# A change to a kernel

A Trainium2 kernel in raw Bass. Each change is traced through the code before it is run; then its result is given, and at the end why.

## The inputs

From the reference program:

~~~python
D_MODEL = 1024
BATCH = 1
SEQ = 512
DEPTH = 1
DEC_BATCH = 8
DEC_SEQ = 4
PAST_LEN = 1024
PAGE_SIZE = 128
HEAD_DIM = 64
FOX_HEADS = 8
DSW_HEADS = 8
FOX_W = FOX_HEADS * HEAD_DIM
DSW_W = DSW_HEADS * HEAD_DIM
DSW_WINDOWS = (128, 512, 2048)
DSW_DILATIONS = (1, 4, 16)
DSW_TAPS = DSW_WINDOWS[0] // DSW_DILATIONS[0] + 1
DSW_MAX_WINDOW = max(DSW_WINDOWS)
FFN_HIDDEN = ((8 * D_MODEL + 3 * 256 - 1) // (3 * 256)) * 256
Q_BLOCK = 128
ROPE_THETA = 10000.0
RMS_EPS = 1e-6
SCALE = HEAD_DIM ** -0.5
FORGET_BIAS_BASE = 2.0
IN_SIZES = (FOX_W, FOX_W, FOX_W, FOX_HEADS, DSW_W, DSW_W, DSW_W, D_MODEL, D_MODEL)
IN_COLS = sum(IN_SIZES)
kernel_name = "fox_dilated_window_hybrid_step"
_drawn_inputs = setup_inputs
def setup_inputs(seed: int = 0) -> dict:
    key = jax.random.key(seed)
    ks = iter(jax.random.split(key, 32))
    f32 = jnp.float32
    def nrm(shape, scale=1.0):
        return scale * jax.random.normal(next(ks), shape, f32)
    n_pages = PAST_LEN // PAGE_SIZE
    n_phys = (5 * DEC_BATCH * n_pages + 3) // 4
    win = min(DSW_MAX_WINDOW, PAST_LEN)
    inp = {}
    inp["x_prompt"] = nrm((BATCH, SEQ, D_MODEL))
    inp["x_sample"] = nrm((DEC_BATCH, DEC_SEQ, D_MODEL))
    inp["cache_k_fox"] = nrm((DEPTH, n_phys, PAGE_SIZE, FOX_HEADS, HEAD_DIM))
    inp["cache_v_fox"] = nrm((DEPTH, n_phys, PAGE_SIZE, FOX_HEADS, HEAD_DIM))
    inp["cache_logf_fox"] = jax.nn.log_sigmoid(
        FORGET_BIAS_BASE + 2.0 * jax.random.uniform(next(ks), (DEPTH, n_phys, PAGE_SIZE, FOX_HEADS), f32)
        + nrm((DEPTH, n_phys, PAGE_SIZE, FOX_HEADS), 0.5))
    inp["state_k_dsw"] = nrm((DEPTH, DEC_BATCH, win, DSW_HEADS, HEAD_DIM))
    inp["state_v_dsw"] = nrm((DEPTH, DEC_BATCH, win, DSW_HEADS, HEAD_DIM))
    inp["page_table"] = jax.random.permutation(next(ks), n_phys)[:DEC_BATCH * n_pages].reshape(
        DEC_BATCH, n_pages).astype(jnp.int32)
    inp["norm1_g"] = 1.0 + nrm((DEPTH, D_MODEL), 0.02)
    inp["w_in"] = nrm((DEPTH, D_MODEL, IN_COLS), D_MODEL ** -0.5)
    inp["b_f"] = FORGET_BIAS_BASE + 2.0 * jax.random.uniform(next(ks), (DEPTH, FOX_HEADS), f32)
    inp["q_norm_fox"] = 1.0 + nrm((DEPTH, HEAD_DIM), 0.02)
    inp["k_norm_fox"] = 1.0 + nrm((DEPTH, HEAD_DIM), 0.02)
    inp["q_norm_dsw"] = 1.0 + nrm((DEPTH, HEAD_DIM), 0.02)
    inp["k_norm_dsw"] = 1.0 + nrm((DEPTH, HEAD_DIM), 0.02)
    inp["w_o_fox"] = nrm((DEPTH, FOX_W, D_MODEL), FOX_W ** -0.5)
    inp["w_o_dsw"] = nrm((DEPTH, DSW_W, D_MODEL), DSW_W ** -0.5)
    inp["w_out"] = nrm((DEPTH, D_MODEL, D_MODEL), D_MODEL ** -0.5)
    inp["norm2_g"] = 1.0 + nrm((DEPTH, D_MODEL), 0.02)
    inp["w_gate"] = nrm((DEPTH, D_MODEL, FFN_HIDDEN), D_MODEL ** -0.5)
    inp["w_up"] = nrm((DEPTH, D_MODEL, FFN_HIDDEN), D_MODEL ** -0.5)
    inp["w_down"] = nrm((DEPTH, FFN_HIDDEN, D_MODEL), FFN_HIDDEN ** -0.5)
    return inp
def setup_inputs(seed=0):
    import zlib
    import numpy as np
    out = dict(_drawn_inputs(seed))
    spreads = {}
    factors = {'cache_logf_fox': 3.939,
     'norm1_g': 2.825,
     'q_norm_fox': 8.0,
     'k_norm_fox': 2.821,
     'q_norm_dsw': 8.0,
     'k_norm_dsw': 3.01,
     'norm2_g': 3.91}
    for name, (base, spread) in spreads.items():
        noise = np.random.default_rng([zlib.crc32(name.encode()), seed]).standard_normal(out[name].shape)
        drawn = base * np.exp(spread * noise) if base else spread * noise
        out[name] = __import__('jax').numpy.asarray(drawn.astype(out[name].dtype))
    for name, factor in factors.items():
        out[name] = (out[name] * factor).astype(out[name].dtype)
    return out
~~~

## The kernel

This version passes the check below. Parts that the changes do not touch are left out, as marked.

~~~python
import concourse.bass as bass
from concourse import mybir
from contextlib import ExitStack
D, TP, DB, DS = 1024, 512, 8, 4
TS = DB * DS
T = TP + TS
HALF = T // 2
KT = D // 128
HD, H = 64, 8
W = H * HD
NPAIR = W // 128
FFN, KF = 2816, 22
PAST, PAGE = 1024, 128
NPG = PAST // PAGE
EPS = 1e-6
NEG = -1e30
PT_ = [128, 128, 128, 128, TS]
FOX, DSW = 0, 1
NCH = [NPG + 1, 6]
NALL = NCH[0] + NCH[1]
NKR = 5
KD = KF // 2
PASSES = ((0, 0), (0, 1), (1, 0))
COL_F, COL_G = 3 * W, 3 * W + H + 3 * W
BLOCKS = [W, 0, 3 * W + H + W, 3 * W + H, 2 * W, 3 * W + H + 2 * W]
C_ID, C_MEAN, C_ONE, C_TRI, C_NTRI, C_LC, C_COS, C_SIN, C_DM, C_FM = 0, 128, 256, 384, 512, 1408, 1920, 2240, 2560, 2584
C_END = 2588
def program(nc, x_prompt, x_sample, cache_k, cache_v, cache_lf, state_k, state_v, page_table, norm1_g, w_in, b_f,
# ... lines 29 to 31 left out
    ALU, ACT, AX = mybir.AluOpType, mybir.ActivationFunctionType, mybir.AxisListType
    ds = bass.ds
    ctx = ExitStack()
    with ctx:
        ctx.enter_context(nc.allow_non_contiguous_dma(reason="small parameter vectors"))
        names = set()
        def sem(name):
            return ctx.enter_context(nc.semaphore(name))
        ARENA = 53184
# ... lines 41 to 43 left out
        def shaped(v, shape):
            if len(shape) == 1:
                return v
            nm = "abcdef"[:len(shape)]
            return v.rearrange(f"p ({' '.join(nm)}) -> p {' '.join(nm)}", **{a: s for a, s in zip(nm, shape)})
        def put(shape, at=None, part=128):
            n = 1
            for s in shape:
                n *= s
            if at is None:
                at = cur[0]
                cur[0] += n + -n % 8
            assert at + n <= ARENA, (at, n)
            count[0] += 1
            return shaped(nc.alloc_sbuf_tensor_at(f"buffer{count[0]}", [part, n], f32, offset=arena_at + 4 * at)[:, :], shape)
        def put_r(name, shape, at):
            n = 1
            for s in shape:
                n *= s
            assert at + n <= ARENA, (at, n)
            t = nc.alloc_sbuf_tensor_at(name, [128, n], mybir.dt.float32r, offset=arena_at + 4 * at)
            return shaped(t[:, :], shape)
        cp = put([C_END + 4])
        ident = cp[:, C_ID:C_ID + 128]
        mean1 = cp[:, C_MEAN:C_MEAN + 128]
        ones = cp[:, C_ONE:C_ONE + 128]
        tri = cp[:, C_TRI:C_TRI + 128]
        ntri = cp[:, C_NTRI:C_NTRI + 896]
# ... lines 72 to 76 left out
        SEL = cur[0]
        sel = put([H, 128], part=8)
        onr = put([W], SEL)
# ... lines 80 to 102 left out
        Z = cur[0]
        WQ = put([2, 4, W], Z)
# ... lines 105 to 116 left out
        PP = put([2, TP], Z + 20480)
        PTs = put([2, TP], Z + 21504)
        Arow = put([2, 128], Z + 27648)
        AT = put([2, NPAIR, T], Z + 27904)
        WR = put([4, 1024], Z)
        WS = put_r("w_split", [2, 2, 1024], Z + 4096)
# ... lines 123 to 126 left out
        lfp = put([NCH[0], H], Z + 27136)
        cneg = put([NCH[0], H], Z + 27208)
        mp = put([128], Z + 27280)
        mcol = put([1], Z + 27408)
        dg = put([64], Z + 27416)
        ps_ = put([64], Z + 27480)
        ri = put([1], Z + 27544)
        KTs = put([3, W], Z + 32256)
        S1 = put([NALL, 32], Z + 33792)
# ... lines 136 to 143 left out
        WSD = put_r("wd_split", [2, 2, KD * 128], Z)
        yT = put([2, T], X2at)
        yst = put([2, 5, 128], X2at + 1088)
        bank = [ctx.enter_context(nc.psum_tensor(f"bank{i}", [128, 512], f32)) for i in range(8)]
        TB = (0, 1, 3)
# ... lines 149 to 185 left out
        vf_in, l_in, vd_in = [sem(s) for s in ("vfox_in", "lfox_in", "vdsw_in")]
        k_in = [sem(f"keys_in{s}") for s in range(NKR)]
        w_in_ = [sem(f"w_in{s}") for s in range(4)]
        wh_ok, wl_ok, prod_ps, g_ok = sem("w_hi"), sem("w_lo"), sem("product_halves"), sem("gate_copied")
        cc_ps, cc_ok = sem("sc_in_psum"), sem("sc_ready")
        kt_ps, kt_a, kt_v, ktq = sem("skT_psum"), sem("skT_act"), sem("skT_dve"), sem("skT_used")
        sc_ps, s1_ok, mp_ok, mt_ps, m_col, dg_ok, mb_ps, sub_ok, sp_ok, sum_ok, so_ps, ri_ok, on_ok, ot_ps, sat_ok = [sem("sa_" + n) for n in (
            "scores", "biased", "chunk_max", "max_T", "max", "max_diag", "max_bc", "shifted", "probs", "sums", "outputs", "recip", "rows", "rows_T", "outT")]
# ... lines 194 to 201 left out
        N_CONST = 10
        block = ctx.enter_context(nc.Block())
        @block.sync
        def _(sp):
# ... lines 206 to 216 left out
            def shift(b):
                sp.dma_start(kds_v[b, 0:PAST - DS], sk_v[b, DS:PAST]).then_inc(cpy, 16)
                sp.dma_start(vds_v[b, 0:PAST - DS], sv_v[b, DS:PAST]).then_inc(cpy, 16)
            for n in range(12):
                blk, kh = n // 2, n % 2
# ... lines 222 to 229 left out
            def pages(b, e, first):
                page = [sp.value_load(ptab[0:1, ds(b * NPG + n, 1)], min_val=0, max_val=n_phys - 1) for n in range(NPG)]
                if not first:
                    sp.wait_ge(cc_ps, b)
                sp.dma_start(lfp[0:DS, NPG, :], lfs_v[ds(b, 1)].rearrange("a g n -> (a g) n")).then_inc(l_in, 16)
                for n in range(NPG):
                    sp.dma_start(lfp[:, n, :], cl_v[ds(page[n], 1)].rearrange("a g n -> (a g) n")).then_inc(l_in, 16)
                for s in range(2):
                    if not first or b:
# ... lines 239 to 241 left out
                for ch in range(NALL):
                    if not (first and ch < NKR):
                        sp.wait_ge(kt_ps, b * NALL + ch - NKR + 1)
                    dst, inc = Kr[:, ch % NKR, :], k_in[ch % NKR]
                    if ch < NPG:
                        sp.dma_start(dst, ck_v[ds(page[ch], 1)].rearrange("a g n -> (a g) n")).then_inc(inc, 16)
                    elif ch == NPG:
                        sp.dma_start(dst[0:DS], kfs_v[ds(b, 1)].rearrange("a g n -> (a g) n")).then_inc(inc, 16)
                    elif ch < NALL - 2:
                        n = ch - NCH[0]
                        sp.dma_start(dst, sk_v[ds(b, 1), 512 + 128 * n:640 + 128 * n].rearrange("a g n -> (a g) n")).then_inc(inc, 16)
                    elif ch == NALL - 2:
                        sp.dma_start(Vd[:, 0, :], sv_v[ds(b, 1), 512:640].rearrange("a g n -> (a g) n")).then_inc(vd_in, 16)
                        sp.dma_start(dst, sk_v[ds(b, 1), 0:512].rearrange("a (g r) n -> (a g) r n", r=16)[:, 0:4, :]).then_inc(inc, 16)
                    else:
                        sp.dma_start(dst[0:DS], kds_v[ds(b, 1), PAST - DS:PAST].rearrange("a g n -> (a g) n")).then_inc(inc, 16)
                    if ch == NKR - 1:
                        if not first:
                            sp.wait_ge(so_ps, b)
                        for n in range(NPG):
                            sp.dma_start(Vf[:, n, :], cv_v[ds(page[n], 1)].rearrange("a g n -> (a g) n")).then_inc(vf_in, 16)
                        sp.dma_start(Vf[0:DS, NPG, :], vfs_v[ds(b, 1)].rearrange("a g n -> (a g) n")).then_inc(vf_in, 16)
                for n in range(1, 4):
                    sp.dma_start(Vd[:, n, :], sv_v[ds(b, 1), 512 + 128 * n:640 + 128 * n].rearrange("a g n -> (a g) n")).then_inc(vd_in, 16)
                sp.dma_start(Vd[:, 4, :], sv_v[ds(b, 1), 0:512].rearrange("a (g r) n -> (a g) r n", r=16)[:, 0:4, :]).then_inc(vd_in, 16)
                sp.dma_start(Vd[0:DS, 5, :], vds_v[ds(b, 1), PAST - DS:PAST].rearrange("a g n -> (a g) n")).then_inc(vd_in, 16)
            pages(0, 0, True)
            pages(1, 1, False)
# ... lines 270 to 280 left out
            with sp.Fori(0, KF // 2) as i:
                for s in range(4):
                    sp.wait_ge(wl_ok, 32 + 4 * i + s - 3)
                    sp.dma_start(ring(s), wg_v[s % 2][:, :, ds((2 * i + s // 2) * 128, 128)]).then_inc(w_in_[s], 32)
            sp.wait_ge(sat_ok, 4 * DB)
            for b in range(5, DB):
                shift(b)
            for n in range(16):
# ... lines 289 to 291 left out
                sp.dma_start(WDr[:, kh], wd_v[:, KD * kh:KD * kh + KD, m * 128:(m + 1) * 128]).then_inc(wd_in[kh], 16)
            sp.wait_ge(cpy, 16 * 2 * DB)
            sp.wait_ge(st_k, 16 * 4)
            sp.wait_ge(st_lf, 16)
# ... lines 296 to 338 left out
        def _(act):
            def squares(ok, used, inn, src, dst):
                for k in range(KT):
                    act.wait_ge(inn, k + 1)
                    if k >= 2:
                        act.wait_ge(used, k - 1)
                    nc.scalar.activation(dst[:, k % 2], src[:, k], ACT.Square).then_inc(ok, 1)
            def stds(used, ok, dst):
                act.wait_ge(used, KT)
                for hf in range(2):
                    nc.scalar.activation(dst[:, hf * HALF:(hf + 1) * HALF], bank[6 + hf][:, 0:HALF], ACT.Sqrt, bias=epsc).then_inc(ok, 1)
            def hi(dst, src, whole, n, done):
                act.wait_ge(whole, n)
                nc.scalar.copy(dst, src).then_inc(done, 1)
            def wq_hi(n):
                act.wait_ge(wq_in[n % 2], 16 * (n // 2) + 16)
                if n >= 2:
                    act.wait_ge(z_ps, 5 * (n - 1))
                nc.scalar.copy(WQs[:, n % 2, 0], WQ[:, n % 2]).then_inc(wqh_ok, 1)
# ... lines 358 to 370 left out
            def rows_block(blk):
                wq_hi(2 * blk + 2)
                for t in range(5):
                    P = PT_[t]
# ... lines 375 to 386 left out
            for k in range(2):
                if k == 0:
                    wq_hi(10)
                for t in range(5):
                    P = PT_[t]
# ... lines 392 to 407 left out
            for h in range(H):
                act.wait_ge(cb_ps, h + 1)
                nc.scalar.copy(negc[:, h], bank[6 + h % 2][:, :]).then_inc(cb_sb, 1)
            def outT(p, i):
                n = 4 * p + i
                act.wait_ge(at_ps, n + 1)
                nc.scalar.copy(AT[:, p // 4, p % 4, i * 128:(i + 1) * 128],
                               bank[6 + i % 2][:, 0:128]).then_inc(at_ok, 1)
            def step(p, u, first=False, last=False):
                if not last:
                    i = u // 2
                    N = 128 * (i + 1)
# ... lines 420 to 422 left out
                if (u - 1) % 2 == 0 and not (first and u < 1):
                    N = 128 * ((u - 1) // 2 + 1)
                    act.wait_ge(pt_ps, 8 * p + u)
                    nc.scalar.copy(PTs[:, 0, 0:N], bank[2][:, 0:N]).then_inc(pt_a, 1)
                if (u - 4) % 2 == 1 and not (first and u < 5):
                    v = (u - 4) % 8
# ... lines 429 to 432 left out
            for u in (1, 3):
                outT(7, (u + 4) // 2)
            def w_hi(c, s, first=False):
                act.wait_ge(w_in_[s], 32 * (c // 4) + 32 if isinstance(c, int) else 8 * (c - s) + 32)
                if not first:
                    act.wait_ge(prod_ps, 2 * c - 2)
                nc.scalar.copy(WS[:, s % 2, 0], WR[:, s]).then_inc(wh_ok, 1)
            def gate(b, s, hf):
                act.wait_ge(prod_ps, 4 * b + 2 * s + hf + 1)
                act.wait_ge(c_in, 16)
                nc.scalar.copy(zg[:, ds(2 * b + s, 1), hf * HALF:(hf + 1) * HALF].rearrange("p a n -> p (a n)"),
                               bank[6 + hf][:, 0:HALF]).then_inc(g_ok, 1)
            act.wait_ge(z_init, 8)
            w_hi(0, 0, True)
            w_hi(1, 1, True)
            with act.Fori(0, DB // 2) as i:
                for e in range(2):
                    b = 2 * i + e
                    for ch in range(0, NALL, 2):
                        act.wait_ge(kt_ps, b * NALL + ch + 1)
                        nc.scalar.copy(KTs[:, ch % 3], bank[TB[ch % 3]][:, :]).then_inc(kt_a, 1)
                    gate(b, 0, 0)
                    gate(b, 0, 1)
                    w_hi(4 * i + 2 * e + 2, (2 * e + 2) % 4)
                    gate(b, 1, 0)
                    act.wait_ge(sub_ok, 2 * b + 2)
                    nc.scalar.activation(S1, S1, ACT.Exp).then_inc(sp_ok, 1)
                    gate(b, 1, 1)
                    w_hi(4 * i + 2 * e + 3, (2 * e + 3) % 4)
            for k in range(2 * NPAIR):
                hi(Ahl[:, 0, k], AT[:, k // NPAIR, k % NPAIR], sat_ok, 4 * DB, ah_ok)
            for m in range(8):
                if m == 0:
                    act.wait_ge(g_ok, 4 * DB)
                nc.scalar.activation(zg[:, m:m + 9:8, :], zg[:, m:m + 9:8, :], ACT.Sigmoid).then_inc(sg_ok, 1)
            for m in range(8):
# ... lines 469 to 480 left out
            def d_hi(n):
                s = n % 2
                act.wait_ge(wd_in[s], 16 * (n // 2) + 16)
                if n >= 2:
                    act.wait_ge(d_ps, n - 1)
                else:
                    act.wait_ge(prod_ps, 2 * 76)
                nc.scalar.copy(WSD[:, s, 0], WDr[:, s].rearrange("p k n -> p (k n)")).then_inc(dh_ok, 1)
            def silu(m, s, last=False):
                c = 32 + 2 * m
                act.wait_ge(prod_ps, 2 * c + 2)
                for hf in range(2):
                    nc.scalar.activation(sg[:, s, hf * HALF:(hf + 1) * HALF], bank[4 * s + hf][:, 0:HALF], ACT.Sigmoid).then_inc(sil_ok, 1)
                if not last:
                    w_hi(c + 2, (2 * s + 2) % 4)
                act.wait_ge(ht_ok, m + 1)
                act.wait_ge(c_in, 16)
                nc.scalar.copy(Hhl[:, 0, ds(m, 1)].rearrange("p a n -> p (a n)"), tmpH).then_inc(hh_ok, 1)
                if not last:
                    w_hi(c + 3, (2 * s + 3) % 4)
# ... lines 501 to 507 left out
            def yrows(m, s, warm):
                act.wait_ge(yt_ps, m + 1)
                if warm:
                    act.wait_ge(y_st[s], 32 * (m // 2) if isinstance(m, int) else 0)
                nc.scalar.copy(yst[:, s, 0:4, :], bank[4 + 2 * s][:, :].rearrange("p (t n) -> p t n", n=128))
                nc.scalar.copy(yst[0:TS, s, 4, :], bank[5 + 2 * s][0:TS, 0:128]).then_inc(yst_ok, 1)
                act.wait_ge(yst_ok, m + 1)
                act.dma_start(yp_v[:, :, ds(m * 128, 128)], yst[:, s, 0:4, :]).then_inc(y_st[s], 16)
                act.dma_start(ys_v[:, ds(m * 128, 128)], yst[0:TS, s, 4, :]).then_inc(y_st[s], 16)
# ... lines 517 to 526 left out
        def _(dve):
            V = nc.vector
# ... lines 529 to 532 left out
            def lo(dst, whole, part, done_hi, n, done):
                dve.wait_ge(done_hi, n)
                V.tensor_tensor(dst, whole, part.bitcast(f32), ALU.subtract).then_inc(done, 1)
            def scaled(std, rok, ok, g, src, sdt, tmp, whole_ok, hi_ok):
                dve.wait_ge(std, 2)
                V.reciprocal(sdt, sdt).then_inc(rok, 1)
                dve.wait_ge(rok, 1)
                for k in range(KT + 1):
                    if k < KT:
                        if k >= 2:
                            dve.wait_ge(ok, k - 1)
                        V.scalar_tensor_tensor(tmp[:, k % 2], src[:, k], g[:, k:k + 1], sdt, ALU.mult, ALU.mult).then_inc(whole_ok, 1)
                    if k >= 1:
                        lo(X2[:, 1, k - 1], tmp[:, (k - 1) % 2], X2[:, 0, k - 1], hi_ok, k, ok)
# ... lines 547 to 565 left out
            def norm_block(blk, rope, i0):
                wq_lo(2 * blk + 2)
                for t in range(5):
                    P = PT_[t]
# ... lines 570 to 576 left out
                for t in range(5):
                    P = PT_[t]
# ... lines 579 to 614 left out
            def step(p, u, kind, first=False, last=False):
                if not last:
                    i, j, e = u // 2, u % 2, u % 4
                    N = 128 * (i + 1)
# ... lines 619 to 644 left out
                if (u - 1) % 2 == 1 and not (first and u < 1):
                    v = (u - 1) % 8
                    N = 128 * (v // 2 + 1)
# ... lines 648 to 664 left out
            part = [slice(0, NCH[0]), slice(NCH[0], NALL)]
            def own(k, j):
                at = 32 * k + DS * j
                return bank[3][64 * j:64 * j + 64, :].rearrange("p (c x) -> p c x", x=128)[:, :, at:at + DS]
            def w_lo(c, s):
                dve.wait_ge(wh_ok, c + 1)
                V.tensor_tensor(WS[:, s % 2, 1], WR[:, s], WS[:, s % 2, 0].bitcast(f32), ALU.subtract).then_inc(wl_ok, 1)
            dve.wait_ge(z_init, 8)
            w_lo(0, 0)
            w_lo(1, 1)
            def batch(b, e):
                dve.wait_ge(cc_ps, b + 1)
                V.tensor_copy(cneg, bank[5][:, 0:72].rearrange("p (c h) -> p c h", h=H)).then_inc(cc_ok, 1)
                for ch in range(1, NALL, 2):
                    dve.wait_ge(kt_ps, b * NALL + ch + 1)
                    V.tensor_copy(KTs[:, ch % 3], bank[TB[ch % 3]][:, :]).then_inc(kt_v, 1)
                dve.wait_ge(cc_ok, b + 1)
                dve.wait_ge(sc_ps, b + 1)
                sc = hq(bank[2][:, 0:NALL * 32].rearrange("p (c n) -> p c n", n=32))
                V.tensor_tensor(hq(S1)[:, part[0]], sc[:, part[0]], cneg.rearrange("p c (h e) -> p c h e", e=1).to_broadcast([128, NCH[0], H, DS]), ALU.add).then_inc(s1_ok, 1)
                V.tensor_tensor(hq(S1)[:, part[1]], sc[:, part[1]], dmask.rearrange("p c (e q) -> p c e q", e=1).to_broadcast([128, NCH[1], H, DS]), ALU.add).then_inc(s1_ok, 1)
                dve.wait_ge(s1_ok, 3 * b + 1)
                V.tensor_tensor(hq(S1)[:, NPG], hq(S1)[:, NPG], fmask.rearrange("p (a q) -> p a q", a=1).to_broadcast([128, H, DS]), ALU.add).then_inc(s1_ok, 1)
                dve.wait_ge(s1_ok, 3 * b + 3)
                for k in range(2):
                    V.reduce_max(mp[:, 32 * k:32 * k + 32], S1[:, part[k]].rearrange("p c n -> p n c"), AX.X).then_inc(mp_ok, 1)
                w_lo(2 * b + 2, (2 * e + 2) % 4)
                dve.wait_ge(mt_ps, b + 1)
                V.reduce_max(mcol[0:64], bank[5][0:64, 0:128], AX.X).then_inc(m_col, 1)
                dve.wait_ge(m_col, b + 1)
                V.tensor_scalar(dg[0:64], ident[0:64, 0:64], mcol[0:64], None, ALU.mult).then_inc(dg_ok, 1)
                dve.wait_ge(mb_ps, b + 1)
                for k in range(2):
                    V.tensor_tensor(S1[:, part[k]], S1[:, part[k]], bank[5][:, 32 * k:32 * k + 32].rearrange("p (a n) -> p a n", a=1).to_broadcast([128, NCH[k], 32]), ALU.subtract).then_inc(sub_ok, 1)
                dve.wait_ge(sp_ok, b + 1)
                for k in range(2):
                    V.reduce_sum(ps_[:, 32 * k:32 * k + 32], S1[:, part[k]].rearrange("p c n -> p n c"), AX.X).then_inc(sum_ok, 1)
                w_lo(2 * b + 3, (2 * e + 3) % 4)
                dve.wait_ge(so_ps, b + 1)
                V.reciprocal(ri[0:64], bank[5][0:64, 0:1]).then_inc(ri_ok, 1)
                dve.wait_ge(ri_ok, b + 1)
                V.tensor_scalar(onr[0:64], bank[4][0:64, :], ri[0:64], None, ALU.mult).then_inc(on_ok, 1)
                dve.wait_ge(ot_ps, b + 1)
                for k in range(2):
                    for j in range(2):
                        V.tensor_copy(AT[64 * j:64 * j + 64, k, :, ds(TP + b * DS, DS)], own(k, j)).then_inc(sat_ok, 1)
            with dve.Fori(0, DB // 2) as i:
                for e in range(2):
                    batch(2 * i + e, e)
            for k in range(2 * NPAIR):
                lo(Ahl[:, 1, k], AT[:, k // NPAIR, k % NPAIR], Ahl[:, 0, k], ah_ok, k + 1, al_ok)
            for m in range(8):
                c0, b0 = 16 + m, 4 * (m % 2)
# ... lines 718 to 741 left out
            scaled(std2_ok, rstd2_ok, u_ok, g2, xT, std2, tmpM, ut_ok, uh_ok)
            def hidden(m, s, last=False):
                b0, c0 = 4 * s, 32 + 2 * m
                dve.wait_ge(sil_ok, 2 * m + 2)
# ... lines 746 to 782 left out
        def _(pe):
            mm = nc.tensor.matmul
            def halves(banks, w, src, ks, done, first=True, last=True):
                for hf in range(2):
                    for n, (a, b) in enumerate(PASSES):
                        for e, k in enumerate(ks):
                            x = mm(banks[hf][:, 0:HALF], w(a, e), src[:, b, k, hf * HALF:(hf + 1) * HALF],
                                   start=(first and n == 0 and e == 0), stop=(last and n == 2 and e == len(ks) - 1))
                    if done is not None:
                        x.then_inc(done, 1)
                return x
# ... lines 794 to 801 left out
            def mean_square(ok, used, src):
                for k in range(KT):
                    pe.wait_ge(ok, k + 1)
                    for hf in range(2):
                        i = mm(bank[6 + hf][:, 0:HALF], mean1, src[:, k % 2, hf * HALF:(hf + 1) * HALF], start=(k == 0), stop=(k == KT - 1))
                    i.then_inc(used, 1)
# ... lines 808 to 816 left out
            def qkv(blk, first):
                for kh in range(2):
                    pe.wait_ge(wql_ok, 2 * blk + kh + 1)
                    for t in range(5):
                        if not first and kh == 0:
                            pe.wait_ge(z_used, 5 * blk + t - 4)
                        for n, (a, b) in enumerate(PASSES):
                            for k in range(4):
                                x = mm(bank[t][:, :], X2[:, a, 4 * kh + k, tile[t]], WQs[:, kh, b, k, :],
                                       start=(kh == 0 and n == 0 and k == 0), stop=(kh == 1 and n == 2 and k == 3))
                        x.then_inc(z_ps, 1)
# ... lines 828 to 854 left out
            def step(p, u, first=False, last=False):
                if not last:
                    i, j = u // 2, u % 2
                    N = 128 * (i + 1)
# ... lines 859 to 861 left out
                    mm(bank[u % 2][:, 0:N], qkT[64 * j:64 * j + 64, 8 + p, i * 128:(i + 1) * 128], qkT[64 * j:64 * j + 64, p, 0:N],
                       start=True, stop=True).then_inc(s_ps, 1)
                if not (first and u < 1) and not (last and u > 0):
                    v = (u - 1) % 8
                    n = 8 * p + u - 1
                    pe.wait_ge(p_ok, n + 1)
                    if not (first and u < 3):
                        e = (8 * p + u - 1 - v % 2) // 2
                        pe.wait_ge(pt_v if v % 2 else pt_a, e)
                    for c in range(v // 2 + 1):
                        x = nc.tensor.transpose(bank[2 + v % 2][:, c * 128:(c + 1) * 128], PP[:, v % 2, c * 128:(c + 1) * 128], ident)
                    x.then_inc(pt_ps, 1)
                if not (first and u < 2):
                    v = (u - 2) % 8
                    n = 8 * p + u - 2
                    e = (8 * p + u - 2 - v % 2) // 2
                    pe.wait_ge(pt_v if v % 2 else pt_a, e + 1)
                    if not (first and u < 4):
                        pe.wait_ge(a_ok, n - 1)
# ... lines 881 to 884 left out
                if (u - 3) % 2 == 1 and not (first and u < 4):
                    block_out(p if u >= 4 else p - 1, ((u - 3) % 8) // 2, first)
            def block_out(p, i, first=False):
                pe.wait_ge(a_ok, 8 * p + 2 * i + 2)
                if not (first and i < 2):
                    pe.wait_ge(at_ok, 4 * p + i - 1)
                nc.tensor.transpose(bank[6 + i % 2][:, 0:128], Arow[:, i % 2, :], ident).then_inc(at_ps, 1)
            for p in range(8):
                for u in range(8):
# ... lines 894 to 900 left out
            def keys_T(b, ch, first):
                if ch >= 3:
                    if ch % 2:
                        pe.wait_ge(kt_a, 8 * b + (ch - 3) // 2 + 1)
                    else:
                        pe.wait_ge(kt_v, 7 * b + (ch - 3) // 2 + 1)
                elif not first:
                    if ch == 2:
                        pe.wait_ge(sat_ok, 4 * b)
                    pe.wait_ge(kt_v if ch == 1 else kt_a, (8 * b - 1, 7 * b, 8 * b)[ch])
                pe.wait_ge(k_in[ch % NKR], 16 * (NALL // NKR * b + ch // NKR) + 16)
                for c in range(NPAIR):
                    x = nc.tensor.transpose(bank[TB[ch % 3]][:, c * 128:(c + 1) * 128], Kr[:, ch % NKR, c * 128:(c + 1) * 128], ident)
                x.then_inc(kt_ps, 1)
            def scores(b, ch):
                pe.wait_ge(kt_v if ch % 2 else kt_a, (7 if ch % 2 else 8) * b + ch // 2 + 1)
                k = 0 if ch < NCH[0] else 1
                for c in range(NPAIR):
                    x = mm(bank[2][:, ch * 32 + c * 8:ch * 32 + c * 8 + 8], KTs[:, ch % 3, c * 128:(c + 1) * 128],
                           Qs[:, k, ds(b, 1), c].rearrange("p a j q -> p (a j q)"), start=True, stop=True)
                return x
            def gate_wait(b, s, hf, first):
                if hf == 0:
                    pe.wait_ge(wl_ok, 2 * b + s + 1)
                if not (first and s == 0):
                    pe.wait_ge(g_ok, 4 * b + 2 * s + hf - 1)
            def gate(s, n):
                hf, p, k = n // 24, n // 8 % 3, n % 8
                a, b = PASSES[p]
                x = mm(bank[6 + hf][:, 0:HALF], WS[:, s, a, k * 128:(k + 1) * 128], X2[:, b, k, hf * HALF:(hf + 1) * HALF], start=(n % 24 == 0), stop=(n % 24 == 23))
                if n % 24 == 23:
                    x.then_inc(prod_ps, 1)
            def batch(b, first):
                pe.wait_ge(l_in, 16 * 9 * (b + 1))
                if not first:
                    pe.wait_ge(sub_ok, 2 * b)
                mm(bank[5][:, 0:72], ntri[:, 384:512], lfp.rearrange("p c h -> p (c h)"), start=True, stop=False)
                for c in range(NPG):
                    x = mm(bank[5][:, 8 * (c + 1):72].rearrange("p (c h) -> p c h", h=H), ntri[:, 768:896],
                           lfp[:, c:c + 1, :].to_broadcast([128, NPG - c, H]), start=False, stop=(c == NPG - 1))
                x.then_inc(cc_ps, 1)
                keys_T(b, 0, first)
                keys_T(b, 1, first)
                gate_wait(b, 0, 0, first)
                gate_wait(b, 0, 1, first)
                if not first:
                    pe.wait_ge(s1_ok, 3 * b - 1)
                for ch in range(NALL):
                    if ch + 2 < NALL:
                        keys_T(b, ch + 2, first)
                    for n in range(3):
                        gate(0, 3 * ch + n)
                    x = scores(b, ch)
                x.then_inc(sc_ps, 1)
                for n in range(45, 48):
                    gate(0, n)
                gate_wait(b, 1, 0, first)
                for n in range(24):
                    gate(1, n)
                pe.wait_ge(mp_ok, 2 * b + 2)
                nc.tensor.transpose(bank[5][:, 0:128], mp, ident).then_inc(mt_ps, 1)
                gate_wait(b, 1, 1, first)
                for n in range(24, 36):
                    gate(1, n)
                pe.wait_ge(dg_ok, b + 1)
                mm(bank[5][:, 0:64], ones[0:64], dg[0:64], start=True, stop=True).then_inc(mb_ps, 1)
                for n in range(36, 48):
                    gate(1, n)
                pe.wait_ge(sum_ok, 2 * b + 2)
                if not first:
                    pe.wait_ge(sat_ok, 4 * b)
                mm(bank[5][0:64, 0:1], ps_, ones[:, 0:1], start=True, stop=True)
                pe.wait_ge(vf_in, 16 * NCH[0] * (b + 1))
                pe.wait_ge(vd_in, 16 * NCH[1] * (b + 1))
                for k in range(2):
                    for ch in range(NCH[k]):
                        x = mm(bank[4][32 * k:32 * k + 32, :], S1[:, ch + k * NCH[0]], (Vf, Vd)[k][:, ch, :], start=(ch == 0), stop=(ch == NCH[k] - 1))
                x.then_inc(so_ps, 1)
                pe.wait_ge(on_ok, b + 1)
                for c in range(NPAIR):
                    x = nc.tensor.transpose(bank[3][:, c * 120:c * 120 + 128], onr[:, c * 128:(c + 1) * 128], ident)
                x.then_inc(ot_ps, 1)
            batch(0, True)
            with pe.Fori(1, DB) as b:
                batch(b, False)
            pe.wait_ge(sat_ok, 4 * DB)
            pe.wait_ge(g_ok, 4 * DB)
            pe.wait_ge(al_ok, 2 * NPAIR)
            def merged(m, s, first):
                pe.wait_ge(wl_ok, 16 + m + 1)
                if not first:
                    pe.wait_ge(tg_ok, 4 * m - 4)
                for hf in range(2):
                    for k in range(2):
                        for n, (a, b) in enumerate(PASSES):
                            for e in range(NPAIR):
                                x = mm(bank[4 * s + 2 * k + hf][:, 0:HALF], WS[:, s, a, (4 * k + e) * 128:(4 * k + e + 1) * 128],
                                       Ahl[:, b, 4 * k + e, hf * HALF:(hf + 1) * HALF], start=(n == 0 and e == 0), stop=(n == 2 and e == NPAIR - 1))
                    x.then_inc(prod_ps, 1)
# ... lines 1000 to 1006 left out
            def out_proj(m, s, first):
                pe.wait_ge(wl_ok, 24 + m + 1)
                if not first:
                    pe.wait_ge(h_ok, m - 1)
                halves(bank[2 * s:2 * s + 2], ring_w(s), X2, range(KT), prod_ps)
# ... lines 1012 to 1018 left out
            def up(m, s, first):
                if not first:
                    pe.wait_ge(ht_ok, m - 1)
                for k in range(2):
                    pe.wait_ge(wl_ok, 32 + 2 * m + k + 1)
                    halves(bank[4 * s + 2 * k:4 * s + 2 * k + 2], ring_w(k), X2, range(KT), prod_ps)
# ... lines 1025 to 1030 left out
            def y_out(m):
                pe.wait_ge(y_ok, m + 1)
                if m >= 2:
                    pe.wait_ge(yst_ok, m - 1)
                b0 = 4 + 2 * (m % 2)
                for t in range(4):
                    nc.tensor.transpose(bank[b0][:, t * 128:(t + 1) * 128], yT[:, m % 2, t * 128:(t + 1) * 128], ident)
                nc.tensor.transpose(bank[b0 + 1][0:TS, 0:128], yT[:, m % 2, TP:T], ident).then_inc(yt_ps, 1)
# ... lines 1039 to 1048 left out
_INS = ["x_prompt", "x_sample", "cache_k_fox", "cache_v_fox", "cache_logf_fox", "state_k_dsw", "state_v_dsw", "page_table",
# ... lines 1050 to 1060 left out
    def log_count(dist):
        n = ((dist >= 0) & (dist <= 128)) * 1 + ((dist >= 0) & (dist <= 512) & (dist % 4 == 0)) + ((dist >= 0) & (dist <= 2048) & (dist % 16 == 0))
        return np.where(n > 0, np.log(np.maximum(n, 1)), NEG)
# ... lines 1064 to 1073 left out
    for ch in range(6):
# ... lines 1075 to 1084 left out
def kernel(**inputs):
# ... lines 1086 to 1091 left out
    for name, a in [(n, inputs[n]) for n in _INS] + [("cpack", cpack), ("selin", selin)]:
        a = np.ascontiguousarray(a)
        arrays["in_" + name] = a
        args.append(nc.dram_tensor("in_" + name, a.shape, mybir.dt.from_np(a.dtype), kind="ExternalInput").ap())
    L = 1
    outs = [(1, TP, D), (DB, DS, D), (L, 1, TP, H, HD), (L, 1, TP, H, HD), (L, 1, TP, H), (L, 1, TP, H, HD), (L, 1, TP, H, HD),
            (L, DB, DS, H, HD), (L, DB, DS, H, HD), (L, DB, DS, H), (L, DB, PAST, H, HD), (L, DB, PAST, H, HD)]
    for i, shape in enumerate(outs):
        args.append(nc.dram_tensor(f"out_{i}", shape, mybir.dt.float32, kind="ExternalOutput").ap())
# ... lines 1101 to 1104 left out
~~~

## The check

Each version is built for the chip and then run in the instruction-level simulator with its race detector on. The run must end, and the outputs must be finite and agree with the reference within bounds. A version can fail by a data race, a semaphore race, a deadlock, NaN or inf, wrong values, a read of memory that it has not written, or a refusal by the build. The simulator fills memory that was never written with NaN and refuses most reads of bytes that still belong to an earlier tile.

## Change 1, to the kernel above

~~~diff
--- before.py
+++ after.py
@@ -251,13 +251,15 @@
                         n = ch - NCH[0]
                         sp.dma_start(dst, sk_v[ds(b, 1), 512 + 128 * n:640 + 128 * n].rearrange("a g n -> (a g) n")).then_inc(inc, 16)
                     elif ch == NALL - 2:
+                        if not first:
+                            sp.wait_ge(so_ps, 2 * b)
                         sp.dma_start(Vd[:, 0, :], sv_v[ds(b, 1), 512:640].rearrange("a g n -> (a g) n")).then_inc(vd_in, 16)
                         sp.dma_start(dst, sk_v[ds(b, 1), 0:512].rearrange("a (g r) n -> (a g) r n", r=16)[:, 0:4, :]).then_inc(inc, 16)
                     else:
                         sp.dma_start(dst[0:DS], kds_v[ds(b, 1), PAST - DS:PAST].rearrange("a g n -> (a g) n")).then_inc(inc, 16)
-                    if ch == NKR - 1:
+                    if ch == 2 * NKR - 1:
                         if not first:
-                            sp.wait_ge(so_ps, b)
+                            sp.wait_ge(so_ps, 2 * b - 1)
                         for n in range(NPG):
                             sp.dma_start(Vf[:, n, :], cv_v[ds(page[n], 1)].rearrange("a g n -> (a g) n")).then_inc(vf_in, 16)
                         sp.dma_start(Vf[0:DS, NPG, :], vfs_v[ds(b, 1)].rearrange("a g n -> (a g) n")).then_inc(vf_in, 16)
@@ -443,22 +445,38 @@
                 nc.scalar.copy(zg[:, ds(2 * b + s, 1), hf * HALF:(hf + 1) * HALF].rearrange("p a n -> p (a n)"),
                                bank[6 + hf][:, 0:HALF]).then_inc(g_ok, 1)
             act.wait_ge(z_init, 8)
+            def keysT(b, ch):
+                act.wait_ge(kt_ps, b * NALL + ch + 1)
+                nc.scalar.copy(KTs[:, ch % 3], bank[TB[ch % 3]][:, :]).then_inc(kt_a, 1)
+            def batch(b, e, first=False, last=False):
+                def keys_next(*chs):
+                    for ch in chs:
+                        if not last:
+                            keysT(b + 1, ch)
+                w_hi(2 * b + 1, 2 * e + 1, first)
+                keys_next(0)
+                gate(b, 0, 0)
+                keys_next(2)
+                act.wait_ge(sub_ok, 2 * b + 2)
+                nc.scalar.activation(S1, S1, ACT.Exp).then_inc(sp_ok, 1)
+                keys_next(4, 6, 8)
+                gate(b, 0, 1)
+                w_hi(2 * b + 2, (2 * e + 2) % 4)
+                keys_next(10)
+                gate(b, 1, 0)
+                keys_next(12, 14)
+                gate(b, 1, 1)
             w_hi(0, 0, True)
-            w_hi(1, 1, True)
-            with act.Fori(0, DB // 2) as i:
+            for ch in range(0, NALL, 2):
+                keysT(0, ch)
+            batch(0, 0, first=True)
+            batch(1, 1)
+            with act.Fori(1, DB // 2 - 1) as i:
                 for e in range(2):
-                    b = 2 * i + e
-                    for ch in range(0, NALL, 2):
-                        act.wait_ge(kt_ps, b * NALL + ch + 1)
-                        nc.scalar.copy(KTs[:, ch % 3], bank[TB[ch % 3]][:, :]).then_inc(kt_a, 1)
-                    gate(b, 0, 0)
-                    gate(b, 0, 1)
-                    w_hi(4 * i + 2 * e + 2, (2 * e + 2) % 4)
-                    gate(b, 1, 0)
-                    act.wait_ge(sub_ok, 2 * b + 2)
-                    nc.scalar.activation(S1, S1, ACT.Exp).then_inc(sp_ok, 1)
-                    gate(b, 1, 1)
-                    w_hi(4 * i + 2 * e + 3, (2 * e + 3) % 4)
+                    batch(2 * i + e, e)
+            batch(DB - 2, 0)
+            batch(DB - 1, 1, last=True)
+            w_hi(17, 1)
             for k in range(2 * NPAIR):
                 hi(Ahl[:, 0, k], AT[:, k // NPAIR, k % NPAIR], sat_ok, 4 * DB, ah_ok)
             for m in range(8):
@@ -665,19 +683,23 @@
             part = [slice(0, NCH[0]), slice(NCH[0], NALL)]
             def own(k, j):
                 at = 32 * k + DS * j
-                return bank[3][64 * j:64 * j + 64, :].rearrange("p (c x) -> p c x", x=128)[:, :, at:at + DS]
+                return bank[4][64 * j:64 * j + 64, :].rearrange("p (c x) -> p c x", x=128)[:, :, at:at + DS]
             def w_lo(c, s):
                 dve.wait_ge(wh_ok, c + 1)
                 V.tensor_tensor(WS[:, s % 2, 1], WR[:, s], WS[:, s % 2, 0].bitcast(f32), ALU.subtract).then_inc(wl_ok, 1)
             dve.wait_ge(z_init, 8)
             w_lo(0, 0)
-            w_lo(1, 1)
-            def batch(b, e):
+            def keysT(b, ch):
+                dve.wait_ge(kt_ps, b * NALL + ch + 1)
+                V.tensor_copy(KTs[:, ch % 3], bank[TB[ch % 3]][:, :]).then_inc(kt_v, 1)
+            def sums_of_logf(b):
                 dve.wait_ge(cc_ps, b + 1)
-                V.tensor_copy(cneg, bank[5][:, 0:72].rearrange("p (c h) -> p c h", h=H)).then_inc(cc_ok, 1)
-                for ch in range(1, NALL, 2):
-                    dve.wait_ge(kt_ps, b * NALL + ch + 1)
-                    V.tensor_copy(KTs[:, ch % 3], bank[TB[ch % 3]][:, :]).then_inc(kt_v, 1)
+                V.tensor_copy(cneg, bank[5][:, 128:200].rearrange("p (c h) -> p c h", h=H)).then_inc(cc_ok, 1)
+            def batch(b, e, last=False):
+                def keys_next(*chs):
+                    for ch in chs:
+                        if not last:
+                            keysT(b + 1, ch)
                 dve.wait_ge(cc_ok, b + 1)
                 dve.wait_ge(sc_ps, b + 1)
                 sc = hq(bank[2][:, 0:NALL * 32].rearrange("p (c n) -> p c n", n=32))
@@ -688,19 +710,24 @@
                 dve.wait_ge(s1_ok, 3 * b + 3)
                 for k in range(2):
                     V.reduce_max(mp[:, 32 * k:32 * k + 32], S1[:, part[k]].rearrange("p c n -> p n c"), AX.X).then_inc(mp_ok, 1)
-                w_lo(2 * b + 2, (2 * e + 2) % 4)
+                keys_next(1)
                 dve.wait_ge(mt_ps, b + 1)
                 V.reduce_max(mcol[0:64], bank[5][0:64, 0:128], AX.X).then_inc(m_col, 1)
                 dve.wait_ge(m_col, b + 1)
                 V.tensor_scalar(dg[0:64], ident[0:64, 0:64], mcol[0:64], None, ALU.mult).then_inc(dg_ok, 1)
+                if not last:
+                    sums_of_logf(b + 1)
                 dve.wait_ge(mb_ps, b + 1)
                 for k in range(2):
                     V.tensor_tensor(S1[:, part[k]], S1[:, part[k]], bank[5][:, 32 * k:32 * k + 32].rearrange("p (a n) -> p a n", a=1).to_broadcast([128, NCH[k], 32]), ALU.subtract).then_inc(sub_ok, 1)
+                keys_next(3)
                 dve.wait_ge(sp_ok, b + 1)
                 for k in range(2):
                     V.reduce_sum(ps_[:, 32 * k:32 * k + 32], S1[:, part[k]].rearrange("p c n -> p n c"), AX.X).then_inc(sum_ok, 1)
-                w_lo(2 * b + 3, (2 * e + 3) % 4)
-                dve.wait_ge(so_ps, b + 1)
+                keys_next(5)
+                w_lo(2 * b + 1, 2 * e + 1)
+                keys_next(7)
+                dve.wait_ge(so_ps, 2 * b + 2)
                 V.reciprocal(ri[0:64], bank[5][0:64, 0:1]).then_inc(ri_ok, 1)
                 dve.wait_ge(ri_ok, b + 1)
                 V.tensor_scalar(onr[0:64], bank[4][0:64, :], ri[0:64], None, ALU.mult).then_inc(on_ok, 1)
@@ -708,9 +735,20 @@
                 for k in range(2):
                     for j in range(2):
                         V.tensor_copy(AT[64 * j:64 * j + 64, k, :, ds(TP + b * DS, DS)], own(k, j)).then_inc(sat_ok, 1)
-            with dve.Fori(0, DB // 2) as i:
+                keys_next(9)
+                w_lo(2 * b + 2, (2 * e + 2) % 4)
+                keys_next(11, 13)
+            sums_of_logf(0)
+            for ch in range(1, NALL, 2):
+                keysT(0, ch)
+            batch(0, 0)
+            batch(1, 1)
+            with dve.Fori(1, DB // 2 - 1) as i:
                 for e in range(2):
                     batch(2 * i + e, e)
+            batch(DB - 2, 0)
+            batch(DB - 1, 1, last=True)
+            w_lo(17, 1)
             for k in range(2 * NPAIR):
                 lo(Ahl[:, 1, k], AT[:, k // NPAIR, k % NPAIR], Ahl[:, 0, k], ah_ok, k + 1, al_ok)
             for m in range(8):
@@ -905,8 +943,6 @@
                     else:
                         pe.wait_ge(kt_v, 7 * b + (ch - 3) // 2 + 1)
                 elif not first:
-                    if ch == 2:
-                        pe.wait_ge(sat_ok, 4 * b)
                     pe.wait_ge(kt_v if ch == 1 else kt_a, (8 * b - 1, 7 * b, 8 * b)[ch])
                 pe.wait_ge(k_in[ch % NKR], 16 * (NALL // NKR * b + ch // NKR) + 16)
                 for c in range(NPAIR):
@@ -930,59 +966,72 @@
                 x = mm(bank[6 + hf][:, 0:HALF], WS[:, s, a, k * 128:(k + 1) * 128], X2[:, b, k, hf * HALF:(hf + 1) * HALF], start=(n % 24 == 0), stop=(n % 24 == 23))
                 if n % 24 == 23:
                     x.then_inc(prod_ps, 1)
-            def batch(b, first):
+            def gates(b, n0, n1, first):
+                for n in range(n0, n1):
+                    if n % 24 == 0:
+                        gate_wait(b, n // 48, n // 24 % 2, first)
+                    gate(n // 48, n % 48)
+            def sums_of_logf(b, first=False):
                 pe.wait_ge(l_in, 16 * 9 * (b + 1))
                 if not first:
-                    pe.wait_ge(sub_ok, 2 * b)
-                mm(bank[5][:, 0:72], ntri[:, 384:512], lfp.rearrange("p c h -> p (c h)"), start=True, stop=False)
+                    pe.wait_ge(cc_ok, b)
+                mm(bank[5][:, 128:200], ntri[:, 384:512], lfp.rearrange("p c h -> p (c h)"), start=True, stop=False)
                 for c in range(NPG):
-                    x = mm(bank[5][:, 8 * (c + 1):72].rearrange("p (c h) -> p c h", h=H), ntri[:, 768:896],
+                    x = mm(bank[5][:, 128 + 8 * (c + 1):200].rearrange("p (c h) -> p c h", h=H), ntri[:, 768:896],
                            lfp[:, c:c + 1, :].to_broadcast([128, NPG - c, H]), start=False, stop=(c == NPG - 1))
                 x.then_inc(cc_ps, 1)
-                keys_T(b, 0, first)
-                keys_T(b, 1, first)
-                gate_wait(b, 0, 0, first)
-                gate_wait(b, 0, 1, first)
-                if not first:
-                    pe.wait_ge(s1_ok, 3 * b - 1)
-                for ch in range(NALL):
-                    if ch + 2 < NALL:
-                        keys_T(b, ch + 2, first)
-                    for n in range(3):
-                        gate(0, 3 * ch + n)
-                    x = scores(b, ch)
-                x.then_inc(sc_ps, 1)
-                for n in range(45, 48):
-                    gate(0, n)
-                gate_wait(b, 1, 0, first)
-                for n in range(24):
-                    gate(1, n)
-                pe.wait_ge(mp_ok, 2 * b + 2)
-                nc.tensor.transpose(bank[5][:, 0:128], mp, ident).then_inc(mt_ps, 1)
-                gate_wait(b, 1, 1, first)
-                for n in range(24, 36):
-                    gate(1, n)
-                pe.wait_ge(dg_ok, b + 1)
-                mm(bank[5][:, 0:64], ones[0:64], dg[0:64], start=True, stop=True).then_inc(mb_ps, 1)
-                for n in range(36, 48):
-                    gate(1, n)
+            def outputs(b, first):
                 pe.wait_ge(sum_ok, 2 * b + 2)
                 if not first:
                     pe.wait_ge(sat_ok, 4 * b)
                 mm(bank[5][0:64, 0:1], ps_, ones[:, 0:1], start=True, stop=True)
-                pe.wait_ge(vf_in, 16 * NCH[0] * (b + 1))
-                pe.wait_ge(vd_in, 16 * NCH[1] * (b + 1))
                 for k in range(2):
+                    pe.wait_ge((vf_in, vd_in)[k], 16 * NCH[k] * (b + 1))
                     for ch in range(NCH[k]):
                         x = mm(bank[4][32 * k:32 * k + 32, :], S1[:, ch + k * NCH[0]], (Vf, Vd)[k][:, ch, :], start=(ch == 0), stop=(ch == NCH[k] - 1))
-                x.then_inc(so_ps, 1)
-                pe.wait_ge(on_ok, b + 1)
-                for c in range(NPAIR):
-                    x = nc.tensor.transpose(bank[3][:, c * 120:c * 120 + 128], onr[:, c * 128:(c + 1) * 128], ident)
-                x.then_inc(ot_ps, 1)
-            batch(0, True)
-            with pe.Fori(1, DB) as b:
-                batch(b, False)
+                    x.then_inc(so_ps, 1)
+            def batch(b, first=False, last=False):
+                if not last:
+                    sums_of_logf(b + 1)
+                    keys_T(b + 1, 0, False)
+                    keys_T(b + 1, 1, False)
+                gates(b, 0, 16, first)
+                pe.wait_ge(mp_ok, 2 * b + 2)
+                nc.tensor.transpose(bank[5][:, 0:128], mp, ident).then_inc(mt_ps, 1)
+                gates(b, 16, 24, first)
+                pe.wait_ge(dg_ok, b + 1)
+                mm(bank[5][:, 0:64], ones[0:64], dg[0:64], start=True, stop=True).then_inc(mb_ps, 1)
+                for ch in range(NALL):
+                    if not last and ch + 2 < NALL:
+                        keys_T(b + 1, ch + 2, False)
+                    if ch < 7:
+                        gates(b, 24 + 2 * ch, 26 + 2 * ch, first)
+                    else:
+                        gates(b, 64 + 4 * (ch - 7), 68 + 4 * (ch - 7), first)
+                    if not last:
+                        x = scores(b + 1, ch)
+                    if ch == 6:
+                        outputs(b, first)
+                        gates(b, 38, 52, first)
+                        pe.wait_ge(on_ok, b + 1)
+                        for c in range(NPAIR):
+                            x = nc.tensor.transpose(bank[4][:, c * 120:c * 120 + 128], onr[:, c * 128:(c + 1) * 128], ident)
+                        x.then_inc(ot_ps, 1)
+                        gates(b, 52, 64, first)
+                if not last:
+                    x.then_inc(sc_ps, 1)
+            sums_of_logf(0, True)
+            keys_T(0, 0, True)
+            keys_T(0, 1, True)
+            for ch in range(NALL):
+                if ch + 2 < NALL:
+                    keys_T(0, ch + 2, True)
+                x = scores(0, ch)
+            x.then_inc(sc_ps, 1)
+            batch(0, first=True)
+            with pe.Fori(1, DB - 1) as b:
+                batch(b)
+            batch(DB - 1, last=True)
             pe.wait_ge(sat_ok, 4 * DB)
             pe.wait_ge(g_ok, 4 * DB)
             pe.wait_ge(al_ok, 2 * NPAIR)
~~~

### Trace

1. Hunks in order.
- SP `pages`: a wait `so_ps >= 2b` goes before the first `Vd` load; the `Vf` loads move to ch 9 behind `so_ps >= 2b-1`.
- ACT: `keysT` copies for batch b+1 are interleaved into batch b; `w_hi` is reordered; the loop is peeled (0, 1, Fori(1,3), 6, 7), then `w_hi(17, 1)`.
- DVE `own`: reads bank[4] instead of bank[3]. `sums_of_logf` reads bank[5][:, 128:200] for b+1 inside batch b. `so_ps` wait becomes 2b+2; `w_lo` is reordered; same peeling.
- PE `keys_T`: the `sat_ok` wait at ch 2 is removed.
- PE batch: log-forget sums go to bank[5][:, 128:200] behind `cc_ok >= b` in place of `sub_ok >= 2b`; keys and scores of b+1 run inside batch b; `so_ps` rises twice a batch; output transposes go to bank[4]; the wait `s1_ok >= 3b-1` is gone.

2. Bank 5, PE `sums_of_logf(b+1)` against DVE reads. Does anything of DVE still read bank 5 when PE writes columns 128:200 at the head of batch b? It waits `cc_ok >= b+1`, the `cneg` copy inside DVE batch b-1. After that copy DVE still reads bank 5 in the subtracts and in `V.reciprocal(ri[0:64], bank[5][0:64, 0:1])`. PE, earlier in batch b-1 at ch 6, passed `pe.wait_ge(on_ok, b)`; `on_ok` follows `ri_ok`, which follows the subtracts. For b=0, `cc_ok >= 1` covers the prologue copy. Closed by `on_ok`.

3. Bank 5, the `mp` transpose. PE waits `mp_ok >= 2b+2` and writes [:, 0:128]. DVE's next bank 5 read is behind `mt_ps >= b+1`. No overlap here.

4. Bank 5, the broadcast matmul against the moved `cneg` copy. DVE batch 0 runs:
- `V.tensor_scalar(dg[0:64], ...).then_inc(dg_ok, 1)`
- `sums_of_logf(1)`: `dve.wait_ge(cc_ps, 2)`, then `V.tensor_copy(cneg, bank[5][:, 128:200]...)`, all 128 partitions
- `dve.wait_ge(mb_ps, 1)`.

PE batch 0 runs `pe.wait_ge(dg_ok, 1)`, then `mm(bank[5][:, 0:64], ones[0:64], dg[0:64], ...)`, 128 output partitions. `cc_ps` reached 2 at the head of PE batch 0, long before, so the copy starts directly after the `dg` instruction, and the same `dg_ok` releases the matmul. Is the matmul ordered with the copy? The PE waits between the transpose and the matmul: `gates(0, 16, 24)` has no n with n%24==0, so no `gate_wait`; only `dg_ok` remains. PE has seen `cc_ok >= 1` only; this copy raises it to 2. DVE waits on `mb_ps` after the copy, not before. Nothing orders them. The columns are disjoint (0:64 against 128:200), but the Trainium skill, page "PSUM — Partial Sum Buffer", states that two engines on one bank and quadrant at once collide even at different addresses, and that guarding must be by bank and quadrant. In the earlier version the copy came before `sc_ps`, `mp_ok` and `dg_ok` on DVE and so was ordered before this write. This is a PSUM bank conflict, in batches 0 to 6, first in batch 0.

5. Is batch 0 reached without a hang? Prologue: PE `keys_T(0, ch)` for ch>=3 waits `kt_a` or `kt_v` for chunk ch-3; ACT and DVE run their `keysT(0, ·)` loops after `w_hi(0)`/`w_lo(0)` and `sums_of_logf(0)`. SP's ch 5 load waits `kt_ps >= 1`. All met. Batch 0: `l_in >= 288` needs `pages(1, ...)`, which waits `cc_ps >= 1`, already given. `keys_T(1, 0)` waits `kt_a >= 7`, `k_in[0] >= 16*3+16 = 64`; SP issues that load behind `kt_ps >= 15+0-5+1 = 11`. In front of it stand the weight loads of `pages` (lines 239 to 241, left out). `gate_wait(0,0,0,first)` needs `wl_ok >= 1`. DVE `keys_next(1)` needs `kt_ps >= 17`, given before the `mp_ok` wait. On printed lines step 4 is reached.

6. `so_ps` counts. After `outputs(b)` k=0 gives 2b+1, k=1 gives 2b+2. SP in pages(b) waits 2b-1 (batch b-1 done with `Vf`) and 2b (done with `Vd`); DVE waits 2b+2. Cycle check: SP at ch 9 of pages(b+1) waits `outputs(b)` at PE ch 6; by then PE needs keys up to ch 8, all issued, and the ch 9 key load precedes the wait. `vf_in` for batch b came in pages(b). Consistent.

7. Hang check inside the ch loop, batch b. `scores(b+1, ch)` for ch 0..6 needs ACT copies 0, 2, 4, 6 and DVE copies 1, 3, 5. ACT copy 0 follows `w_hi(2b+1)`, which waits `prod_ps >= 4b` (gates of batch b-1); `gate(b,0,0)` needs 4b+1, given at n=23. Copy 2 needs `keys_T(b+1, 2)` at PE ch 0, after `mb_ps`. Exp waits `sub_ok`. DVE copy 3 precedes `sp_ok`; PE issues `keys_T(3)` at ch 1 needing only copy 0. DVE copy 5, `w_lo(2b+1)`, copy 7 precede the `so_ps` wait; `keys_T(7)` is at ch 5. `gates(38, 52)` at n=48 waits `wl_ok >= 2b+2` and `g_ok >= 4b+1`: both given. ACT `gate(b,0,1)` follows copy 8 (PE ch 6) and needs n=47. At ch 9, n=72 waits `g_ok >= 4b+2`. ACT copy 10 (PE ch 8) precedes `gate(b,1,0)`. No cycle. Gate ranges 0-24, 24-38, 38-64, 64-96 cover all 96.

8. Bank 2 without the `s1_ok` wait. `scores(b+1, 0)` writes bank 2 after `mp_ok >= 2b+2`, which follows `s1_ok >= 3b+3`. Closed by `mp_ok`.

9. Bank 4. Transposes wait `on_ok >= b+1`, the read of bank[4][0:64]; `own` reads after `ot_ps`; the next `outputs` waits `sat_ok >= 4(b+1)`. Bank 3 now serves key transposes only, so the removed `sat_ok` wait guarded nothing that remains.

10. `S1` and `cneg`. DVE writes `S1` for b+1 after its `so_ps >= 2b+2` wait, so PE's reads are done. The `cneg` overwrite follows `s1_ok >= 3b+3`. The `lfp` reload waits `cc_ps >= b`. Accumulation bits: the sums group opens and ends with no other `start=True` into bank 5 in between. `w_hi(1,1,first)` targets `WS[:,1]`, unused yet; `w_hi(2b+2)` waits `prod_ps >= 4b+2`, the end of reads of `WS[:,0]`. Totals of `wh_ok` and `wl_ok` remain 18.

11. Weighing. One fault stands on printed lines: the PE write `mm(bank[5][:, 0:64], ...)` and the DVE read of bank[5][:, 128:200] are both released by the `dg` instruction and nothing orders them. It is present on every schedule from batch 0. Open points are the weight-load waits in `pages`, left out, and whether the detector counts disjoint columns of one bank as a conflict; if it does not, the version would likely pass. The forecast is a PSUM bank conflict on bank 5.

Verdict before the run: it fails with a data race (chance of passing: 17 in 100).

### Result

The version failed with a data race.

~~~text
PsumBankConflict: PSUM bank conflict (core 0): PE WRITE(bank5) and the earlier DVE READ(bank5) both use PSUM bank 5, partitions 0-31, and nothing orders them: the earlier instruction is DVE instruction #589 and engine PE is only synchronized with DVE instructions through #588.
Prior Instruction I-3697 : DVE TensorCopy wait:S[sc_in_psum]>=2 out=[dt.float32@buffer46_98_set:[[72, 128], [1, 72]]] in=[dt.float32@bank5_set+128:[[512, 128], [1, 72]]]  update:S[sc_ready]++1
Current Instruction I-6057 :  PE Matmult wait:S[sa_max_diag]>=1 out=[dt.float32@bank5_set:[[512, 128], [1, 64]]] in=[dt.float32@buffer49_101_set:[[64, 64], [1, 64]], dt.float32@buffer1_49_set+256:[[2592, 64], [1, 128]]] start_tensor_calc=True stop_tensor_calc=True tile_size=(64, 128) tile_position=(0, 0)  update:S[sa_max_bc]++1
~~~

## Trying a fix

Step 4 found this fault. DVE #589 is I-3697, the moved `cneg` copy of batch 0; PE holds only `dg_ok`, hence #588. I-6057 is the broadcast matmul. It must wait for the copy: `cc_ok >= b + 2`, absent in the last batch, which has no copy.

~~~diff
--- before.py
+++ after.py
@@ -1000,4 +1000,6 @@
                 nc.tensor.transpose(bank[5][:, 0:128], mp, ident).then_inc(mt_ps, 1)
                 gates(b, 16, 24, first)
+                if not last:
+                    pe.wait_ge(cc_ok, b + 2)
                 pe.wait_ge(dg_ok, b + 1)
                 mm(bank[5][:, 0:64], ones[0:64], dg[0:64], start=True, stop=True).then_inc(mb_ps, 1)
~~~

The prologue raises `cc_ok` to 1 and the copy in batch b raises it to b+2, so the matmul follows the read of bank 5. That copy needs only `cc_ps >= b + 2`, given at the head of the PE batch, and precedes the `mb_ps` wait, so no cycle arises. The last batch skips the wait, since the total is 8. What remains is a second fault hidden in later batches, likely around the left-out weight waits of `pages`; the printed counts speak against it. Chance of passing: 84 in 100.

The patched version passed the check.

The passing run confirms that the wait on `cc_ok` closes the bank 5 conflict and brings no deadlock in the simulator; the patched version was not run on a chip. It cures the fault: the matmul now follows the copy's read. It gives up the forbidden overlap of those two instructions; the early sums and the pipelining stay. From the printed lines, moving the copy behind `dve.wait_ge(mb_ps, b + 1)` would also order the pair, but no run tested that. The forecast's second fault, a guess at left-out weight waits, did not show.

## Why change 1 failed

The rule, from the Trainium skill, page "PSUM — Partial Sum Buffer", is that two engines may not use one bank and quadrant without an order, even at disjoint columns. Before the change the copy stood at the head of DVE `batch`, ahead of the `dg` instruction, so `dg_ok` covered it. On a chip, by the same page, an overlap in time raises a collision error and mostly gives the reader wrong data; whether the two overlap there is not run.

The trace in hindsight. The forecast of the failure was right, and step 4 decided it. The result settles the doubt of step 11: the detector counts disjoint columns of one bank as a conflict. Step 5 rested on left-out weight-load lines in `pages`; the failing run reached the matmul of batch 0, and the patched version, with only the wait added, ran to the end, which bears out steps 2, 3 and 5 to 10 in the simulator. The trace named no second fault, and none showed.

To carry over. When a PSUM read is moved within a pipeline and shares a bank with other results, check that it is ordered against every other engine's accesses to that bank in the same quadrants, before and after it: the next such access must wait, directly or through another engine, for a semaphore that the read itself, or a later compute instruction or drain of the reading engine, raises. Disjoint columns do not protect it.
